# A change to a kernel

A Trainium2 kernel in raw Bass. Each change is traced through the code before it is run; then its result is given, and at the end why.

## The inputs

From the reference program:

~~~python
D_MODEL = 1024
BATCH = 1
SEQ = 1024
DEPTH = 2
DEC_BATCH = 8
DEC_SEQ = 4
PAST_LEN = 2048
PAGE_SIZE = 128
N_MIXERS = 4
GROUP_W = D_MODEL // N_MIXERS
HEAD_DIM = 64
N_HEADS = GROUP_W // HEAD_DIM
CONV_W = 3
DIL_PAIRS = ((128, 1), (512, 4), (2048, 16))
DIL_BLOCK = 128
MAX_WINDOW = 2048
DSA_TOPK = 256
DSA_QBLOCK = 128
IDX_HEADS = 4
IDX_DIM = 32
CHUNK = 128
GMLP_GROUPS = 4
ROPE_THETA = 500000.0
ROPE_FRAC = 4
D_FF = -(-8 * D_MODEL // (3 * 256)) * 256
EPS = 1e-6
SPLIT_SIZES = (GROUP_W,) * 9 + (IDX_HEADS * IDX_DIM, IDX_DIM, IDX_HEADS) + (GROUP_W,) * 2
PROJ_COLS = sum(SPLIT_SIZES)
ATTN_SCALE = HEAD_DIM ** -0.5
kernel_name = "hymba_conv_dilated_dsa_gmlp_step"
_drawn_inputs = setup_inputs
def setup_inputs(seed: int = 0) -> dict:
    key = jax.random.key(seed)
    ks = jax.random.split(key, 24)
    n_pages = PAST_LEN // PAGE_SIZE
    n_pool = (5 * DEC_BATCH * n_pages) // 4
    wb = min(MAX_WINDOW, PAST_LEN)
    def nrm(k, shape, s=1.0):
        return s * jax.random.normal(k, shape, jnp.float32)
    perm = jax.random.permutation(ks[8], n_pool)
    page_table = perm[:DEC_BATCH * n_pages].reshape(DEC_BATCH, n_pages).astype(jnp.int32)
    return {
        "x_prompt": nrm(ks[0], (BATCH, SEQ, D_MODEL)),
        "x_sample": nrm(ks[1], (DEC_BATCH, DEC_SEQ, D_MODEL)),
        "cache_conv_a": nrm(ks[2], (DEPTH, DEC_BATCH, CONV_W - 1, GROUP_W)),
        "cache_k_b": nrm(ks[3], (DEPTH, DEC_BATCH, wb, N_HEADS, HEAD_DIM)),
        "cache_v_b": nrm(ks[4], (DEPTH, DEC_BATCH, wb, N_HEADS, HEAD_DIM)),
        "cache_k_c": nrm(ks[5], (DEPTH, n_pool, PAGE_SIZE, N_HEADS, HEAD_DIM)),
        "cache_v_c": nrm(ks[6], (DEPTH, n_pool, PAGE_SIZE, N_HEADS, HEAD_DIM)),
        "cache_kidx_c": nrm(ks[7], (DEPTH, n_pool, PAGE_SIZE, IDX_DIM)),
        "page_table": page_table,
        "w_in": nrm(ks[9], (DEPTH, D_MODEL, PROJ_COLS), D_MODEL ** -0.5),
        "conv_w_a": nrm(ks[10], (DEPTH, CONV_W, GROUP_W), 0.5),
        "ln_g_d": 1.0 + nrm(ks[11], (DEPTH, GROUP_W), 0.05),
        "ln_b_d": nrm(ks[12], (DEPTH, GROUP_W), 0.02),
        "w_s_d": nrm(ks[13], (DEPTH, GMLP_GROUPS, CHUNK, CHUNK), CHUNK ** -0.5),
        "b_s_d": 1.0 + nrm(ks[14], (DEPTH, GMLP_GROUPS, CHUNK), 0.1),
        "w_o": nrm(ks[15], (DEPTH, D_MODEL, D_MODEL), D_MODEL ** -0.5),
        "w_gate": nrm(ks[16], (DEPTH, D_MODEL, D_FF), D_MODEL ** -0.5),
        "w_up": nrm(ks[17], (DEPTH, D_MODEL, D_FF), D_MODEL ** -0.5),
        "w_down": nrm(ks[18], (DEPTH, D_FF, D_MODEL), D_FF ** -0.5),
        "g_pre_mix": 1.0 + nrm(ks[19], (DEPTH, D_MODEL), 0.05),
        "g_post_mix": 1.0 + nrm(ks[20], (DEPTH, D_MODEL), 0.05),
        "g_pre_ffn": 1.0 + nrm(ks[21], (DEPTH, D_MODEL), 0.05),
        "g_post_ffn": 1.0 + nrm(ks[22], (DEPTH, D_MODEL), 0.05),
    }
def setup_inputs(seed=0):
    import zlib
    import numpy as np
    out = dict(_drawn_inputs(seed))
    spreads = {}
    factors = {'ln_b_d': 2.872}
    for name, (base, spread) in spreads.items():
        noise = np.random.default_rng([zlib.crc32(name.encode()), seed]).standard_normal(out[name].shape)
        drawn = base * np.exp(spread * noise) if base else spread * noise
        out[name] = __import__('jax').numpy.asarray(drawn.astype(out[name].dtype))
    for name, factor in factors.items():
        out[name] = (out[name] * factor).astype(out[name].dtype)
    return out
~~~

## The kernel

This version passes the check below. Parts that the changes do not touch are left out, as marked.

~~~python
from contextlib import ExitStack, contextmanager
import numpy as np
import concourse.bass as bass
from concourse import mybir
ALU = mybir.AluOpType
ACT = mybir.ActivationFunctionType
AX = mybir.AxisListType
F32 = mybir.dt.float32
BF16 = mybir.dt.bfloat16
I32 = mybir.dt.int32
F32R = mybir.dt.float32r
P = 128
D = 1024
DEPTH = 2
SEQ = 1024
# ... lines 16 to 35 left out
TILES = SEQ // P + 1
PT = SEQ // P
T = SEQ + NS
# ... lines 39 to 46 left out
FAR_TILES = (PAST - 512) // 16 * DT // P
NEAR_TILES = 512 // P
BT = FAR_TILES + NEAR_TILES
CT = PAGES
# ... lines 51 to 61 left out
def tok(n):
    return P if n < PT else NS
# ... lines 64 to 70 left out
def constants():
# ... lines 72 to 107 left out
    pos = np.zeros((TILES, P), np.float32)
    pos[:PT] = np.arange(SEQ).reshape(PT, P)
    pos[PT, :NS] = PAST + t
# ... lines 111 to 122 left out
def program(nc, io):
    nc.disable_value_cache = True
    with ExitStack() as es:
# ... lines 126 to 168 left out
        c.rope_h = sb("rope_h", [P, TILES, HD // 2])
        c.rope_i = sb("rope_i", [P, TILES, IXD // 2])
# ... lines 171 to 193 left out
def load_x(c, st):
    nc, io, ps, xT, hT = c.nc, c.io, c.ps, c.xT, c.hT
    PIECES = ((0, 3), (3, 6), (6, TILES))
    at = lambda p_: slice(PIECES[p_][0] * P, min(PIECES[p_][1] * P, T))
    wide = lambda p_: at(p_).stop - at(p_).start
    xt = nc.alloc_sbuf_tensor_at("x_tok", [P, TILES, D], F32, offset=c.m_at)
# ... lines 200 to 206 left out
    x_in = [s(f"in{n}") for n in range(TILES)]
# ... lines 208 to 211 left out
    with nc.Block() as block:
        @block.sync
        def _(sp):
# ... lines 215 to 217 left out
            for n in range(TILES):
                src = io["x_prompt"][0, n * P:n * P + P, :] if n < PT else io["x_sample"].rearrange("b t d -> (b t) d")
# ... lines 220 to 224 left out
            sp.dma_start(c.rope_h[:, :, :], io["rope_h"].rearrange("p (n w) -> p n w", n=TILES)).then_inc(rope_in, 16)
            sp.dma_start(c.rope_i[:, :, :], io["rope_i"].rearrange("p (n w) -> p n w", n=TILES)).then_inc(rope_in, 16)
# ... lines 227 to 240 left out
        def _(pe):
            def turn(*tiles):
                for n in tiles:
# ... lines 244 to 270 left out
        def _(act):
# ... lines 272 to 275 left out
            def keep(*tiles):
                for n in tiles:
# ... lines 278 to 303 left out
        def _(dve):
            def keep(*tiles):
                for n in tiles:
# ... lines 307 to 330 left out
def mixer_buffers(c, st):
# ... lines 332 to 337 left out
    c.v = {"b": sb("v_b", [P, TILES, GW]), "c": sb("v_c", [P, TILES, GW])}
    c.chunk = {"b": 2, "c": 4}
    c.wi = sb("wi", [P, TILES, IXH])
    c.mask_c = sb("mask_c", [P, P * PT * (PT + 1) // 2], BF16)
    c.mask_s = sb("mask_s", [NS, PAST + NS], BF16)
    c.vn = sb("vn", [P, TILES, GW])
# ... lines 344 to 392 left out
             (late, 2, 4), (c.ki_in[:, :, :, :].rearrange("p i b d -> p (i b d)"), 0, 4)]
    return [room[:, 1024 * i:1024 * i + 1024] for room, a, e in rooms for i in range(a, e)]
def gather_sample_page(c, pool, which, ci, b, slot):
    entry = b * (CT // 4) + ci
    pages = c.io[f"cache_{which}_c"].rearrange("l g (j c) h d -> (l g j) (c h d)", c=4)
    pool.indirect_dma_start(page_slots(c)[slot], None, pages,
                            bass.IndirectOffsetOnAxis(ap=c.page_rows[:, entry:entry + 1], axis=0)).then_inc(c.pages_in[slot], 16)
def mask_at(n):
    return slice(P * n * (n + 1) // 2, P * (n + 1) * (n + 2) // 2)
def mix_in(c, st):
    nc, io, ps, hT, l = c.nc, c.io, c.ps, c.hT, c.l
    sb = lambda name, shape, dt=F32: c.sb(name, shape, dt, stack=st)
    s = c.layer_sem
    W = c.W
    c.phase_sems.extend(c.early_sems)
    NSTAGE = 4
    stage = sb("stage", [P, NSTAGE, GW])
    part = sb("sample_part", [P, GW])
    r1, r2 = sb("rope_1", [P, 5, HD // 4]), sb("rope_2", [P, 5, HD // 4])
    st6, mv, ln_r = sb("ln_stats", [P, TILES, 6]), sb("ln_mv", [P, TILES, 2]), sb("ln_r", [P, TILES])
    NKS = PAST + NS
    score = {n: sb(f"score_{n}", [P, (n + 1) * P])[:, :] for n in range(TOPK // P, PT)}
    score["s"] = c.acT.rearrange("p k t -> p (k t)")[:NS, 0:NKS]
    junk = {x: c.mask_s[:, :] if x == "s" else c.mask_c[:, mask_at(x)] for x in score}
    causal, rep_heads, sum_heads, new_ok, bounds = c.causal, c.rep_heads, c.sum_heads, c.new_ok, c.bounds
    w_cols = sb("wi_col", [P, 1])
    late_v, late_e = c.vn[:, :, :].rearrange("p n t -> p (n t)"), c.ext_p[:, :, :].rearrange("p k t -> p (k t)")
    relu = late_v[:, 0:2048].rearrange("p (h t) -> p h t", h=IXH)
    ixz = late_v[:, 0:1024].rearrange("p (b t) -> p b t", b=DB)
    ixf, R = late_v[:, 1024:1152], late_v[:, 1152:1664]
    qi4 = c.acT.rearrange("p k t -> p (k t)")[:NS, 0:IXH * P].rearrange("p (h r d) -> p h r d", h=IXH, r=4)
    qi_tok = late_v[:NS, 2176:2304]
    ki4 = late_e[:, 0:NSTAGE * P].rearrange("p (e r d) -> p e r d", e=NSTAGE, r=4)
    ki_t = late_e[:, 0:1024].rearrange("p (b t) -> p b t", b=DB)
    own = late_e[:, 1024:2048].rearrange("p (b t) -> p b t", b=DB)
    late_k = c.ki_in[:, :, :, :].rearrange("p a b t -> p (a b t)")
    at_k = [0]
    def of_pages(rows, n):
        at_k[0] += n
        return late_k[:rows, at_k[0] - n:at_k[0]]
    equal = of_pages(P, NKS // 2).bitcast(BF16)
    ln_g, ln_b = of_pages(P, GW), of_pages(P, GW)
    cw = of_pages(P, 6).rearrange("p (k i) -> p k i", k=2)
    buf = of_pages(2 * DB, GW)
    NST = 2 + 2 * DB
    state, state_t = of_pages(P, 2 * NST).rearrange("p (k i) -> p k i", k=2), of_pages(NST, GW)
    ws, wT = (of_pages(P, 4 * P).rearrange("p (g t) -> p g t", g=4) for _ in range(2))
    w4 = of_pages(NS, 4 * NS).rearrange("p (g t) -> p g t", g=4)
    b_pair = of_pages(2, 4 * P).rearrange("p (k n t) -> p k n t", k=2, n=2)
    of_half = of_pages(2, P)
    tril, rep_step, own_step = of_pages(P, P), of_pages(DT, NS), of_pages(NS, NS)
    assert at_k[0] <= PAST // 512 * DB * P
    by_dve, by_act = SLOTS[:N_COUNTED], SLOTS[N_COUNTED:]
    ND, NSL = N_COUNTED, len(SLOTS)
    at = {x: slice(j, j + 1) for j, x in enumerate(SLOTS)}
    rows = {x: NS if x == "s" else P for x in SLOTS}
    count, sign, bound, exact = (sb(f"sel_{n}", [P, NSL]) for n in ("count", "sign", "bound", "exact"))
    prefix, cand, ok, low, high, flip = (sb(f"sel_{n}", [P, NSL], I32) for n in ("prefix", "cand", "ok", "low", "high", "flip"))
    rank_max = sb("rank_max", [P, NSL])
    w_in, ki_sem, in_, late_in = c.w_in, c.ki_sem, c.const_in, s("late_in")
    part_kept = s("part_kept")
    proj_done, freed_act, freed_dve = s("proj_done"), s("proj_freed_act"), s("proj_freed_dve")
    rope_1, rope_2, roped = s("rope_1"), s("rope_2"), s("roped")
    tp_done, tp_freed = s("tp_done"), s("tp_freed")
    staged_out = [s(f"staged_out{i}") for i in range(NSTAGE)]
    v_out = s("v_out")
    mv_set, mv_done, ln_rooted, ln_inv, ln_1, ln_2, ln_done, stats_done = (
        s(f"ln_{n}") for n in ("set", "mv", "rooted", "inv", "1", "2", "done", "stats_done"))
    heads_done, relud, relu_used = s("ix_heads"), s("ix_relu"), s("ix_relu_used")
    names = ("zeroed", "qi4", "ixq_turned", "ixf", "ixz", "w_col", "ki_turned", "ki_copied", "s_heads", "s_relu", "s_sum",
             "s_kept", "step", "cand", "counted", "ended", "unsigned", "sel", "united", "mask")
    q = {n: s(f"ix_{n}") for n in names}
    buf_turned, buf_set, ws_turned, ws_masked, w4_made, w4_masked, gated, gate_kept = (
        s(f"side_{n}") for n in ("buf_turned", "buf_set", "ws_turned", "ws_masked", "w4_made", "w4_masked", "gated", "gate_kept"))
    tap, state_set, state_turned, state_copied, state_out = (s(f"conv_{n}") for n in ("tap", "state_set", "state_turned", "state_copied", "state_out"))
    blocks = BLOCKS
    IX, CV, CQ, CK, DV, A0, A1, BQ, BK, BV, AB, DU = range(len(blocks))
    ROWS = (IX, CV, CQ, CK, DV, BQ, BK, BV)
    loads, at_w = [], [0, 0]
    for g, parts in enumerate(blocks):
# ... lines 473 to 481 stand in the diff
    roping = [i for i, (g, n, _) in enumerate(units) if g in (IX, CQ, CK, BQ, BK)]
    rope_at = {i: r for r, i in enumerate(roping)}
# ... lines 484 to 489 stand in the diff
    SAMPLE_AT = CHUNK_AT + len(chunks)
    SPREAD_AT = SAMPLE_AT + HC + 3
    BITS = 31
    CONST_AT, LN_AT, TAP_AT, GATE_AT = first[A0], first[A0] + 1, first[BQ] + 1, first[BK]
    NGATE = PT // 2 + 1
    jobs = [("step", j) for j in range(BITS)] + [("end", 0)] + [("mask", j) for j in range(len(MASKED))]
    cost = {"step": lambda j: 5000, "end": lambda j: 8000, "mask": lambda j: 500 + 4.6 * (NKS if MASKED[j] == "s" else (MASKED[j] + 1) * P)}
    ends = [sum(cost[kind](j) for kind, j in jobs[:x + 1]) for x in range(len(jobs))]
    SLOT_TILES = range(TOPK // P, PT)
    due, done_by = -5000, {}
    for i in range(SPREAD_AT, NU):
        due += ((3500 if units[i][1] < PT else 1500) - (900 if i in rope_at else 0)) if units[i][0] in ROWS else 4300
        done_by[i] = sum(e <= due for e in ends)
    left = slice(NEXT_LEFT if l else FIRST_LEFT, T)
    wide = left.stop - left.start
    assert T0 * P <= FIRST_LEFT and T0 * P <= NEXT_LEFT
    NORM_AT = T0 - 1
    second = slice(3 * P, 6 * P)
    g_y, g_x, rstd_y, rstd_x = c.gains[:, 2, :], c.gains[:, 3, :], c.rstd_y[:, 0:wide], c.rstd_x[:, 0:wide]
    left_inv, left_scaled, left_x, left_sq, left_side, left_kept, left_sum, left_root, left_inv_x, left_h = (
        s(f"left_{n}") for n in ("inv", "scaled", "x", "sq", "side", "kept", "sum", "root", "inv_x", "h"))
    second_inv, second_h = s("second_inv"), s("second_h")
    bank = [i % 2 if i < SPREAD_AT else (0, 1, 5, 6, 7)[(i - SPREAD_AT) % 5] for i in range(NU)]
    turn_bank = [2 if i + TURN_LAG < SPREAD_AT or r % 2 else 4 for r, i in enumerate(roping)]
    turned_before = [max((x for x in range(r) if turn_bank[x] == turn_bank[r]), default=None) for r in range(NTP)]
    before = [max((j for j in range(i) if bank[j] == bank[i]), default=None) for i in range(NU)]
    of_dve = [g in (AB, DU) or g in (A0, A1) and n == 1 for g, n, _ in units]
    def parts_at(g):
        return T0 if g == IX else T1 if g == CV else 0
    def wait_freed(eng, i):
        eng.wait_ge(freed_dve if of_dve[i] else freed_act, sum(of_dve[j] == of_dve[i] for j in range(i + 1)))
    def staged(r, e):
        return sum(units[roping[x]][0] in (IX, CK, BK) for x in range(r) if x % NSTAGE == e)
    def kv_rows(name, n):
        if n < PT:
            return io["p_" + name][l][0].rearrange("s h d -> s (h d)")[n * P:(n + 1) * P]
        return io["s_" + name][l].rearrange("b t h d -> (b t) (h d)")
    def kidx_rows(n):
        return io["p_kidx_c"][l][0][n * P:(n + 1) * P] if n < PT else io["s_kidx_c"][l].rearrange("b t d -> (b t) d")
    with nc.Block() as block:
        @block.sync
        def _(sp):
            sp.dma_start(late_e[:, 1024:2048], io["own_col"]).then_inc(in_, 16)
            if l:
                sp.wait_ge(left_x, KC)
                sp.dma_start(c.xpark.rearrange("p (k t) -> p k t", k=KC)[:, :, left], c.xT[:, :, left]).then_inc(c.x_last_parked, 16)
            nv = 0
            for i, (g, n, _) in enumerate(units):
                m = tok(n)
                if g in (CV, BV):
                    wait_freed(sp, i)
                    sp.dma_start(kv_rows("v_c" if g == CV else "v_b", n), c.v["c" if g == CV else "b"][:m, n, :]).then_inc(v_out, 16)
                    nv += 1
                if i in rope_at:
                    r = rope_at[i]
                    sp.wait_ge(roped, r + 1)
                    if g == IX:
                        sp.dma_start(kidx_rows(n), stage[:m, r % NSTAGE, 4 * IXD:5 * IXD]).then_inc(staged_out[r % NSTAGE], 16)
                    elif g in (CK, BK):
                        sp.dma_start(kv_rows("k_c" if g == CK else "k_b", n), stage[:m, r % NSTAGE, :]).then_inc(staged_out[r % NSTAGE], 16)
                if i + 1 == block_end[g] and g + 2 < len(blocks):
                    sp.wait_ge(proj_done, i + 1)
                    load_columns(c, sp, g + 2, l)
                if i == SPREAD_AT:
                    sp.wait_ge(q["ki_turned"], HC)
                    sp.dma_start(ln_g, io["ln_g_d"][l].rearrange("(o n) -> o n", o=1).to_broadcast([P, GW])).then_inc(late_in, 16)
                    sp.dma_start(ln_b, io["ln_b_d"][l].rearrange("(o n) -> o n", o=1).to_broadcast([P, GW])).then_inc(late_in, 16)
                    for k in range(2):
                        sp.dma_start(cw[:, k, :], io["conv_w_a"][l].rearrange("i (k p) -> p k i", p=P)[:, k, :]).then_inc(late_in, 16)
                    sp.dma_start(buf, io["cache_conv_a"][l].rearrange("b i n -> (b i) n")).then_inc(late_in, 16)
                    sp.dma_start(ws, io["w_s_d"][l].rearrange("g t s -> t g s")).then_inc(late_in, 16)
                    for n_ in range(2):
                        sp.dma_start(b_pair[:, :, n_, :], io["b_s_d"][l].rearrange("(k e) t -> e k t", k=2)).then_inc(late_in, 16)
                    sp.dma_start(of_half, io["of_half"]).then_inc(late_in, 16)
                    sp.dma_start(tril, io["tril_t"]).then_inc(late_in, 16)
                    sp.dma_start(rep_step, io["rep_step"]).then_inc(late_in, 16)
                    sp.dma_start(own_step, io["own_step"]).then_inc(late_in, 16)
                if i == first[BV]:
                    sp.wait_ge(ln_done, TILES)
                    sp.dma_start(io["s_v_d"][l].rearrange("b t n -> (b t) n"), c.vn[:NS, PT, :]).then_inc(v_out, 16)
# ... lines 570 to 580 left out
        def _(pe):
            def project(i):
                g, n, th = units[i]
                if i == 0 or units[i - 1][0] != g:
# ... lines 585 to 589 left out
                if i >= T0 + T1:
                    pe.wait_ge(left_h, KC)
                if g in ROWS:
                    m, w = tok(n), sum(x for _, x in blocks[g])
                    if n == parts_at(g):
                        for k in range(KC):
                            pe.matmul(ps[k % 4 * NS:k % 4 * NS + NS, bank[i], GW:GW + w], hT[:, k, cols(PT)], W[:, g % 2, k, 0:w],
                                            start=(k < 4), stop=(k >= 4), skip_group_check=True)
                    if n == PT:
                        pe.wait_ge(in_, NCONST)
                        pe.wait_ge(part_kept, ROWS.index(g) + 1)
# ... lines 601 to 609 left out
            def turn(r):
                g, n, _ = units[roping[r]]
# ... lines 612 to 615 left out
                if g == IX:
# ... lines 617 to 623 left out
            def index_heads(k):
                n, a, w = chunks[k]
# ... lines 626 to 631 left out
            def turn_queries():
# ... lines 633 to 636 left out
                pe.matmul(ps[:, 3, P:P + IXH], rep_heads[:, :], c.wi[:NS, PT, :], start=True, stop=True).then_inc(q["ixq_turned"], 1)
            def turn_pages(ch):
                if ch == 0:
                    pe.wait_ge(relud, IXH * len(chunks))
# ... lines 641 to 682 left out
            def gate(x):
# ... lines 684 to 688 left out
                tiles = range(2 * x, min(2 * x + 2, TILES))
                for k in range(2):
                    if tiles[0] < PT:
# ... lines 692 to 696 left out
                for j, n in enumerate(tiles):
                    m = tok(n)
                    pe.wait_ge(ln_done, n + 1)
                    for g in range(4):
                        out = ps[64 * (g % 2):64 * (g % 2) + 64, 3, g // 2 * 2 * P + j * P:g // 2 * 2 * P + j * P + m]
                        ins = pe.matmul(out, c.vn[:m, n, g * 64:(g + 1) * 64], wT[:, g, :] if n < PT else w4[:, g, :],
# ... lines 703 to 745 left out
        def _(act):
            def unload(i):
                g, n, th = units[i]
                act.wait_ge(proj_done, i + 1)
                if g in ROWS:
# ... lines 751 to 755 left out
                    if i in rope_at:
# ... lines 757 to 761 left out
                        w = IXW if g == IX else GW
                        dst = stage[:m, r % NSTAGE, 0:w]
                    else:
                        w = GW
                        dst = c.vn[:m, n, :] if g == DV else c.v["c" if g == CV else "b"][:m, n, :]
# ... lines 767 to 783 left out
            def index_relu(k):
                n, a, w = chunks[k]
# ... lines 786 to 802 left out
            def unturn(r):
                g, n, _ = units[roping[r]]
                m, x = tok(n), "c" if g in (CQ, CK) else "b"
                act.wait_ge(tp_done, r + 1)
                dst = c.mT[:, c.chunk[x]:c.chunk[x] + 2, cols(n)] if g in (CQ, BQ) else c.kT[x][:, :, cols(n)]
                act.activation(dst, ps[:, turn_bank[r], 0:2 * P].rearrange("p (q t) -> p q t", q=2)[:, :, 0:m], ACT.Copy).then_inc(tp_freed, 1)
            def keep_index(r):
                n = units[roping[r]][1]
# ... lines 811 to 814 left out
                if n == T0:
# ... lines 816 to 818 left out
            def keep_gate(x):
                act.wait_ge(gated, x + 1)
                m = 2 * P if 2 * x + 1 < TILES else NS
# ... lines 822 to 842 left out
            for i in range(NU):
                if i - TURN_LAG in rope_at and units[i - TURN_LAG][0] == IX:
# ... lines 845 to 861 left out
                if i == LN_AT:
                    act.wait_ge(mv_done, TILES)
# ... lines 864 to 874 left out
        def _(pool):
# ... lines 876 to 881 left out
            for n in range(TILES):
# ... lines 883 to 885 left out
            for n in range(TILES):
# ... lines 887 to 889 left out
            for n in range(TILES):
# ... lines 891 to 896 left out
            pool.wait_ge(heads_done, len(chunks))
# ... lines 898 to 907 left out
        def _(dve):
# ... lines 909 to 914 left out
            def rotate(i):
                g, n, _ = units[i]
                r = rope_at[i]
                m, e = tok(n), rope_at[i] % NSTAGE
                H, w, tab = (5, IXD, c.rope_i) if g == IX else (4, HD, c.rope_h)
# ... lines 920 to 933 left out
                if g == IX:
# ... lines 935 to 939 left out
                    if n == PT:
# ... lines 941 to 943 left out
            def index_scores(k):
                n, a, w = chunks[k]
# ... lines 946 to 957 left out
            def repeat_queries():
                dve.wait_ge(roped, TILES)
# ... lines 960 to 1089 left out
            def multiply(i):
                g, e, th = units[i]
# ... lines 1092 to 1149 left out
            for i in range(NU):
                g, n, th = units[i]
# ... lines 1152 to 1197 left out
def attend(c, st):
# ... lines 1199 to 1214 left out
    S = sb("scores", [P, 2, 2, SEQ])
    PTs = sb("probs_t", [P, 2, PT, P])
# ... lines 1217 to 1222 left out
    jobs = [(x, n, p) for x in order for n in reversed(range(PT)) for p in range(2)]
# ... lines 1224 to 1233 left out
    tiles = {"b": BT, "c": CT}
    QB = 4
    qz = {x: of_h(2, DB, 32) for x in "bc"}
    SS = {x: of_h(tiles[x] * P + NS) for x in "bc"}
# ... lines 1238 to 1244 left out
    chunks = {"b": [(0, FAR_TILES), (FAR_TILES, NEAR_TILES)], "c": [(4 * i, 4) for i in range(CT // 4)]}
    kitems = [(x, ci, a, nt, b) for x in order for ci, (a, nt) in enumerate(chunks[x]) for b in range(DB)]
# ... lines 1247 to 1249 left out
    NQ_C = len(chunks["c"]) * DB // QB
# ... lines 1251 to 1267 left out
        before = [j for j in range(i % NSLOT, i + 1, NSLOT)]
# ... lines 1269 to 1285 left out
    pgroups = [(x, a, min(4, tiles[x] - a)) for x in order for a in range(0, tiles[x], 4)]
# ... lines 1287 to 1296 left out
    for i, (Q, hf, j) in enumerate(halves):
# ... lines 1298 to 1304 left out
        if j == QB - 2:
# ... lines 1306 to 1310 left out
            if b and hf and ci == len(chunks[x]) - 1:
# ... lines 1312 to 1357 left out
    with nc.Block() as block:
# ... lines 1359 to 1384 left out
        def _(pe):
# ... lines 1386 to 1429 left out
            def quad(Q, hf):
# ... lines 1431 to 1434 left out
                if u == 0 and hf == 0:
                    pe.wait_ge(q["qz"], 2 * order.index(x) + 2)
                    n = ci + (len(chunks["c"]) + 1 if x == "b" else 0)
# ... lines 1438 to 1449 left out
            def new_keys(x):
                pe.wait_ge(q["spilt"], len(chunks["c"]) + (1 + len(chunks["b"]) if x == "b" else 0))
# ... lines 1452 to 1474 left out
            def value_group(g):
                x, ci, a, nt, b0 = kitems[QB * g]
                u = b0 // QB
                if g in (0, NQ_C):
                    wait_probs(NPC if x == "c" else len(pgroups))
                    if x == "c":
                        pe.wait_ge(q["spilt"], len(chunks["b"]) + len(chunks["c"]) + 2)
                    for h in range(2):
                        pe.matmul(ps[:, V_BANK[x], h * GW:(h + 1) * GW], PSs[x][:NS, tiles[x], :], c.v[x][:NS, PT, :],
# ... lines 1484 to 1486 left out
                for t in range(nt):
                    for j in range(QB):
                        src = slots[(NK + QB * g + j) % NSLOT].rearrange("p (t n) -> p t n", t=4)
                        ins = pe.matmul(ps[32 * j:32 * j + 32, V_BANK[x], u * GW:(u + 1) * GW], PSs[x][:, a + t, 32 * j:32 * j + 32],
                                        src[:, t, :], start=False, stop=(ci == len(chunks[x]) - 1 and t == nt - 1), skip_group_check=True)
# ... lines 1492 to 1593 left out
        def _(dve):
# ... lines 1595 to 1631 left out
            def spill(x, ci):
                a, nt = chunks[x][ci]
# ... lines 1634 to 1640 left out
            def soft(x):
                xi, N = order.index(x), tiles[x] * P
# ... lines 1643 to 1729 left out
def channel(c, st):
# ... lines 1731 to 1760 left out
    HT = T // 2
    QT = HT // 2
    HK = KC // 2
# ... lines 1764 to 1771 left out
    K1, K2, T1, T2 = slice(0, HK), slice(HK, KC), slice(0, HT), slice(HT, T)
    comb_hi["s7"], comb_raw["s7"], comb_lo["s7"] = x_comb[:, K1, T1], xT[:, K2, T1], x_comb[:, K2, T1]
    comb_hi["s6"], comb_raw["s6"], comb_lo["s6"] = x_comb[:, K2, T2], xT[:, K1, T2], x_comb[:, K1, T2]
    A11, A12, A21, A22 = xT[:, K1, T1], xT[:, K2, T1], xT[:, K1, T2], xT[:, K2, T2]
# ... lines 1776 to 1778 left out
    operand = [(act_hi[:, K1, T1], act_lo[:, K1, T1]), (act_hi[:, K2, T2], act_lo[:, K2, T2])] + \
# ... lines 1780 to 1800 left out
    S, R, PB, V = half(0), half(2), half(4), half(6)
# ... lines 1802 to 1832 left out
    y_halves = [(n, half_) for n in range(5) for half_ in range(2)] + [(n, half_) for half_ in range(2) for n in range(5, TILES)]
# ... lines 1834 to 1884 left out
    with nc.Block() as block:
        @block.sync
        def _(sp):
# ... lines 1888 to 1899 left out
            def park_pair(pair, which):
                sp.wait_ge(a_mul, 4 * pair + which + 1)
                tile, i, t = ((a12, 1, T1), (a21, 0, T2), (t1[1], 0, T1), (t3[1], 1, T2))[which]
# ... lines 1903 to 1980 left out
            def store_y(i):
# ... lines 1982 to 1984 left out
                dst = io["y_prompt"][0, n * P:n * P + m, w] if n < PT else io["y_sample"].rearrange("b t d -> (b t) d")[:, w]
# ... lines 1986 to 2762 left out
~~~

## The check

Each version is built for the chip and then run in the instruction-level simulator with its race detector on. The run must end, and the outputs must be finite and agree with the reference within bounds. A version can fail by a data race, a semaphore race, a deadlock, NaN or inf, wrong values, a read of memory that it has not written, or a refusal by the build. The simulator fills memory that was never written with NaN and refuses most reads of bytes that still belong to an earlier tile.

## Change 1, to the kernel above

~~~diff
--- before.py
+++ after.py
@@ -473,9 +473,10 @@
         at_w[g % 2] += 16 * len(parts)
         loads.append(at_w[g % 2])
     T0, T1 = 5, 3
-    units = [(g, n, 0) for g, tiles in ((IX, range(T0)), (CV, range(T1)), (IX, range(T0, TILES)), (CV, range(T1, TILES))) for n in tiles]
+    units = [(g, n, 0) for g, tiles in ((IX, range(T0)), (CV, range(T1)), (IX, range(T0, TILES)), (CV, range(T1, PT)),
+                                                 (CQ, (0,)), (CV, (PT,))) for n in tiles]
     for g in range(CQ, len(blocks)):
-        units += [(g, n, 0) for n in range(TILES)] if g in ROWS else [(g, e, th) for e in range(2) for th in range(3)]
+        units += [(g, n, 0) for n in range(g == CQ, TILES)] if g in ROWS else [(g, e, th) for e in range(2) for th in range(3)]
     NU = len(units)
     first = {g: min(i for i, u in enumerate(units) if u[0] == g) for g in range(len(blocks))}
     block_end = [max(i for i, u in enumerate(units) if u[0] == g) + 1 for g in range(len(blocks))]
@@ -484,6 +485,7 @@
     NTP = len(roping)
     TURN_LAG = 4
     chunks = [(n, a, min(512, (n + 1) * P - a)) for n in range(TOPK // P, PT) for a in range(0, (n + 1) * P, 512)]
+    chunks[2], chunks[3] = chunks[3], chunks[2]
     HC = PAST // 512
     NCONST, NLATE = 16 * 6, 16 * 12
     CHUNK_AT = T0 + T1
~~~

### Trace

1. Hunks in order.
- `units`: the CV tail stops at tile 7, then CQ tile 0, then CV tile PT=8. It touches unit numbering, `W` slots, `bank[i]`, `part`, `part_kept`, `stage` and `proj_done`.
- The CQ loop starts at tile 1, since `range(g == CQ, TILES)` is `range(1, 9)`.
- `chunks[2]` and `chunks[3]` change places: index head scores, `relu` and `score[4]`.

2. Numbering. IX 0-4 are units 0..4, CV 0-2 are 5..7, IX 5-8 are 8..11. CV 3-8 were 12..17 with CQ 0 at 18. Now CV 3-7 are 12..16, CQ 0 is 17, CV 8 is 18, and CQ 1-8 are 19..26. NU is unchanged. `first[CQ]`=17, `block_end[CV]`=19 and `block_end[CQ]`=27 (as before). Each (g, tile) pair still occurs once.

3. Are the weights in place for CQ at 17? `W[:, g % 2]` gives CQ slot 0, shared with IX. SP loads g+2=2 at `i + 1 == block_end[g]` for IX, so at i=11 after `proj_done` 12. CV keeps slot 1, and CK's load into it now follows `wait_ge(proj_done, 19)`, after CV 8. The PE's weight wait on a change of g is left out. Returning to a block already happens at unit 8, and `loads[CV]` is not exceeded by an overwrite of slot 1 before 19. The slots hold.

4. PSUM banks. 10 chunks (1+1+2+2+2+2), CHUNK_AT=8, SAMPLE_AT=18, HC=4, SPREAD_AT=25. Units 17 and 18 use banks 1 and 0; `before[18]`=16 and `before[17]`=15. Bank 0 for unit 18 therefore needs only unit 16 drained.

5. The sample partial sums. `if n == parts_at(g)` with `parts_at(CQ)`=0 makes unit 17 issue the four-strip sample matmuls for CQ into `ps[..., bank[17], GW:GW + w]`. ACT is the `act.activation` side that unloads ROWS units after `act.wait_ge(proj_done, i + 1)`; the result goes to `part`, announced by `part_kept`. The line doing the copy is left out, but `part = sb("sample_part", [P, GW])` is a single buffer with no slot index, and `part_kept` counts one per ROWS block.

6. Who reads `part`? Units with n == PT: `pe.wait_ge(part_kept, ROWS.index(g) + 1)`, then the combining matmul. Old order: IX writes at 8, reads at 11; CV writes at 12, reads at 17; CQ writes at 18, reads at 26. Every write for the next block follows `proj_done` of a unit later than the previous read, so the single buffer was safe.

7. New order: IX writes at 8, reads at 11; CV writes at 12; CQ writes at 17; CV reads at 18; CQ reads at 26. Does anything order ACT's CQ write with PE's CV read? PE at 18 waits `part_kept >= 2`, already met by the CV copy of unit 12, and its bank needs unit 16. ACT at 17 waits `proj_done >= 18`, given when unit 17 ends, before unit 18's matmuls. The two run unordered on the same bytes. If ACT comes first, CV's sample row receives CQ's partials; if PE comes first, the value is right. Neither printed wait separates them.

8. Could ACT's left-out lines in `unload` close it? A wait for CV's reader would have to name unit 18 ahead of the copy of unit 17. Nothing printed does that, and the old order needed none.

9. Rope places. CQ 0 is still rank 9, stage slot 1; `turn_bank[9]` is 2, since 21 < 25. SP at i=17 waits `roped >= 10`, then stores CV 8 at i=18 after `wait_freed`, whose count includes unit 17. Each is supplied by units no later than its own, so no cycle shows.

10. Chunk swap. n=4 gives (0,512) and (512,128). The second now comes at k=2, unit 10. It needs index keys of tile 4, unit 4, turned with lag 4 at unit 8. The two chunks write disjoint columns of `score[4]`, and widths travel with the tuple. The waits inside `index_heads` are left out; the key tile is ready by the schedule.

11. Weighing. The chunk swap and the weight slots hold. The fault is `part`: the ACT copy for CQ against the PE read for CV 8, with no semaphore between, in both layers. It is unordered on every schedule, so the race detector should report it ahead of any value comparison; wrong values would be its consequence. Forecast: a data race on `sample_part`.

Verdict before the run: it fails with a data race (chance of passing: 5 in 100).

### Result

The version failed with a data race.

~~~text
RaceCondition: Single-core race (core 0)
WRITE(sample_part_0) without proper synchronization with prior op READ(sample_part_0) which is PE instruction #318, but this WRITE is only synchronized with PE instructions through #313.
Prior Instruction I-866 :  PE Matmult wait:S[part_kept_0]>=2 out=[dt.float32@ps_set:[[4096, 32], [1, 256]]] in=[dt.float32@sample_part_0_set:[[256, 128], [1, 256]], dt.float32@sum_heads_55_set:[[32, 128], [1, 32]]] start_tensor_calc=True stop_tensor_calc=True tile_size=(128, 32) tile_position=(0, 0)  update:S[proj_done_0]++1
Current Instruction I-2244 : ACT Activation wait:S[proj_done_0]>=18 out=[dt.float32@sample_part_0_set:[[256, 128], [1, 256]]] in=[dt.float32@ps_set+768:[[4096, 128], [1, 256]], 0, 1, 0] func=ActivationFunctionType.Copy  update:S[part_kept_0]++1
~~~

## Trying a fix

Step 7 found it: the ACT write I-2244, waiting `proj_done` >= 18, is unit 17's CQ copy; the PE read I-866, waiting `part_kept` >= 2, is unit 18's CV combine. Moving CQ's partials to tile 1, unit 19, puts their copy behind that read.

~~~diff
--- before.py
+++ after.py
@@ -518,5 +518,5 @@
     of_dve = [g in (AB, DU) or g in (A0, A1) and n == 1 for g, n, _ in units]
     def parts_at(g):
-        return T0 if g == IX else T1 if g == CV else 0
+        return T0 if g == IX else T1 if g == CV else 1 if g == CQ else 0
     def wait_freed(eng, i):
         eng.wait_ge(freed_dve if of_dve[i] else freed_act, sum(of_dve[j] == of_dve[i] for j in range(i + 1)))
~~~

Unit 19's copy waits for `proj_done` >= 20, which comes after unit 18's read, and unit 26 still waits for `part_kept` >= 3. The count per block and both moved tiles stay as they are. The ACT lines that choose the unit for the copy are left out; they likely call `parts_at`, since IX and CV already use tiles other than 0. A mismatch there, or a hidden fault in the chunk swap, is the remaining risk. Chance of passing: 88 in 100.

The patched version passed the check.

The run confirms the order: CQ's copy now follows CV's read, and the check passes; the patched version was not run on a chip. That the left-out ACT lines follow `parts_at` was the forecast's guess, and the pass agrees with it. The patch cures the fault and adds no wait. It gives up only the place of CQ's sample partials, unit 19 instead of 17; both moved tiles stay. The chunk swap passed with the rest but was not tested alone.

## Why change 1 failed

The rule, from the message, is that a write must be synchronised with the prior read of the same bytes. Before the change the order of the units gave this for `part`: CV's read stood at unit 17 and CQ's partials at unit 18, so ACT's copy waited for a `proj_done` count that PE posts after the read.

The Trainium skill's architecture overview calls unsynchronised concurrent access to the same memory a real hazard. A chip could therefore mix CQ's partials into CV's sample rows.

The trace in hindsight. The forecast was right, by the true cause. Step 7 decided it. Steps 5 and 8 rested on left-out lines of `unload`, and the message now shows the copy with its wait on unit 17 and none on the read. Steps 3 and 10 rested in part on the left-out waits of `project` and `index_heads`. The swap of `chunks[2]` and `chunks[3]` and both moved tiles remain in the patched version, so the check accepts them together.

To carry over. When units of different blocks are interleaved, list the writes and reads of each single buffer that the blocks share, and check that a chain of waits or an explicit drain puts each next write after the completion of every read of the value before it. Here that chain is one wait, whose `proj_done` count has to reach past the read.
